# A change to a kernel

A Trainium2 kernel in raw Bass. Each change is traced through the code before it is run; then its result is given, and at the end why.

## The inputs

From the reference program:

~~~python
D_MODEL = 2048
BATCH = 1
SEQ = 256
DEPTH = 1
HEAD_DIM = 128
BRANCH_W = D_MODEL // 2
N_BRANCH = 3
NSA_HEADS = BRANCH_W // HEAD_DIM
NSA_KV_HEADS = NSA_HEADS // 4
NSA_GROUP = NSA_HEADS // NSA_KV_HEADS
CMP_BLOCK = 32
CMP_STRIDE = 16
SEL_BLOCK = 64
SEL_TOPK = 16
WINDOW = 512
Q_BLOCK = 128
SEL_QCHUNK = 16
SB_HEADS = BRANCH_W // HEAD_DIM
HG_DK = 128
HG_DV = 128
HG_HEADS = BRANCH_W // HG_DV
HG_CHUNK = 64
D_FF = 256 * ((8 * D_MODEL // 3 + 255) // 256)
CONV_W = 3
REL_BUCKETS = 32
REL_MAX_DIST = 128
EPS = 1e-6
NEG = -1e30
TINY = 1e-30
NSA_Q = NSA_HEADS * HEAD_DIM
NSA_KV = NSA_KV_HEADS * HEAD_DIM
NSA_GATE = 3 * NSA_HEADS
SB_W = SB_HEADS * HEAD_DIM
HG_KW = HG_HEADS * HG_DK
HG_VW = HG_HEADS * HG_DV
SPLIT_SIZES = (NSA_Q,) + (NSA_KV,) * 6 + (NSA_GATE,) + (SB_W,) * 3 + (HG_KW, HG_KW, HG_VW, HG_VW, N_BRANCH * D_MODEL)
IN_COLS = sum(SPLIT_SIZES)
N_HEADS = 4
BRANCH_WIDTH = N_HEADS * HEAD_DIM
N_BRANCHES = 4
DIFF_DIM = HEAD_DIM // 2
IDX_HEADS = 16
def setup_inputs(seed=0):
    out = dict(first_inputs(seed))
    for name, value in second_inputs(seed + 1).items():
        if name != "x":
            out[name + "_2"] = value
    return out
def setup_inputs(seed=0):
    import zlib
    import numpy as np
    out = dict(_drawn_inputs(seed))
    spreads = {}
    factors = {'norm_attn': 3.96,
     'nsa_q_gain': 8.0,
     'nsa_k_gain': 8.0,
     'cmp_pos': 8.0,
     'rel_bias': 7.347,
     'hg_norm_gain': 8.0,
     'norm_ffn': 4.158,
     'conv_b': 4.206,
     'diff_lq1_2': 64.0,
     'diff_lk1_2': 6.183,
     'diff_lq2_2': 42.048,
     'diff_lk2_2': 31.096,
     'diff_subln_w_2': 42.788,
     'norm_w_2': 3.713,
     'fox_b_f_2': 8.0}
    for name, (base, spread) in spreads.items():
        noise = np.random.default_rng([zlib.crc32(name.encode()), seed]).standard_normal(out[name].shape)
        drawn = base * np.exp(spread * noise) if base else spread * noise
        out[name] = jnp.asarray(drawn.astype(out[name].dtype))
    for name, factor in factors.items():
        out[name] = (out[name] * factor).astype(out[name].dtype)
    return out
~~~

## The kernel

This version passes the check below. Parts that the changes do not touch are left out, as marked.

~~~python
from contextlib import ExitStack
import math
import concourse.bass as bass
import numpy as np
from concourse import mybir
F32 = mybir.dt.float32
F32R = mybir.dt.float32r
I32 = mybir.dt.int32
ALU = mybir.AluOpType
ACT = mybir.ActivationFunctionType
AX = mybir.AxisListType.X
T = 256
P = 128
D = 2048
KT = D // P
HEADS = 8
KV = 2
HEADS2 = 4
# ... lines 19 to 21 left out
CMP_L = 32
IDX_HEADS = 16
TOPK = T // 4
EPS = 1e-6
# ... lines 26 to 42 left out
N_SB1 = 8
N_HG = 32
N_CW = 4
WOVEN = (0, 1, 0, 0, 1, 0)
# ... lines 47 to 71 left out
def use(n):
    if n < B_WOVEN + len(WOVEN):
        return n - WOVEN[:max(0, n - B_WOVEN)].count(0)
# ... lines 75 to 77 left out
def stream_index(n):
    if isinstance(n, int) and B_WOVEN <= n < B_WOVEN + len(WOVEN):
# ... lines 80 to 86 stand in the diff
C_GT = C_HGM + 7 * P
C_ROW = C_GT + P
N_CONST = C_ROW + 1
V_ATTN, V_FFN, V_N2, V_FIN = 0, 16, 32, 48
V_QG, V_KG, V_HG, V_SUB = 64, 65, 68, 69
V_CONV = 70
V_POS = V_CONV + 4 * 2 * FT
V_W2 = V_POS + 2 * CMP_L
V_BF = V_W2 + 2 * P
V_LAM = V_BF + HEADS2
N_VEC = V_LAM + 4
# ... lines 98 to 102 left out
def build(nc, wstream, xT_d, const_d, vec_d, tab_d, hot_d, out):
# ... lines 104 to 108 left out
    with ExitStack() as ctx:
        base = (nc.sbuf_base + 63) // 64 * 64
        TILE = T * 4
# ... lines 112 to 115 left out
        o_ar = o_hl + KT * TILE
        o_small = o_ar + 92 * TILE
        top = [o_small]
        def at(name, shape, offset, dt=F32):
            return nc.alloc_sbuf_tensor_at(name, shape, dt, offset=offset)
        def small(name, cols, dt=F32):
            t = at(name, [P, cols], top[0], dt)
            top[0] += (cols * 4 + 31) // 32 * 32
            return t
# ... lines 125 to 129 left out
        XR = at("XR", [P, KT, T], o_hh)
        A = at("arena", [P, 92, T], o_ar)
        SCR = at("scratch", [P, KT * T], o_ar + 76 * TILE)
        XT = at("XT", [P, KT, T], o_ar + 76 * TILE)
        GL = at("GL", [P, KT * T], o_hl)
        XT1 = A[:, 8:24, :]
        XT2 = A[:, 0:16, :]
# ... lines 137 to 143 stand in the diff
        ACTH, ACTL = ACTX[:, 0, :, :], ACTX[:, 1, :, :]
        cbuf = at("cbuf", [P, 2, 2, T], o_ar + 88 * TILE)
        YH = at("YH", [P, 16, T], o_ar + 40 * TILE, F32R)
        YL = at("YL", [P, 16, T], o_ar + 58 * TILE, F32R)
        XG = [XT, A[:, 72:88, :], GL[:, :].rearrange("p (k t) -> p k t", t=T), XT2]
        U_STEP = (16, 32, 36)
        UX = [at(f"UX{i}", [P, KT + d, T], o_ar + a * TILE, F32R) for i, (a, d) in enumerate(zip((40, 24, 8), U_STEP))]
        UH = [u[:, 0:KT, :] for u in UX]
        UL = [u[:, d:d + KT, :] for u, d in zip(UX, U_STEP)]
        NM = [XG[0], XG[1], A[:, 60:76, :], A[:, 40:56, :]]
# ... lines 154 to 159 stand in the diff
        gates = small("gates", T)
        gate6 = small("gate6", HEADS * 6)
        gtmp = small("gtmp", 64)
        sc = small("sc", 32)
        st = small("st", 32)
        kc = small("kc", 32)
        vc = small("vc", T)
        gl = small("gl", 64 * 5)
        fsig = [gates, vc]
        tm = small("tm", 2 * 32)
        lsf = small("lsf", 5 * 8)
        sel = small("sel", 24)
        top8 = small("top8", 16)
        lam = small("lam", 16)
        gring = [[SCR[:, 3072 + i * T:3072 + (i + 1) * T] for i in range(4)],
                 [A[:, 56, :], A[:, 57, :], gates[:, :], vc[:, :]]]
        assert top[0] <= nc.sbuf_usable_end, (top[0], nc.sbuf_usable_end)
# ... lines 177 to 183 stand in the diff
        def token_half(h):
            return slice(h * P, h * P + P)
# ... lines 186 to 194 left out
        def halves(bank):
            return bank.rearrange("p (c t) -> p t c", c=2)
        names = """gains_in ones_in const_in tab_in bias_rows bias_evac row_out bias_out
 sq_ready sq_sum acc_ready xg_ready xg_h xg_l f_taps hp_ready rstd_ready ss_ready ln_ready fin_out hh_ready h_ready
 fin_sq warm_zero hi_ready lo_ready hi_piece lo_piece x_high x_low gemm_done evac_done
 act_step dve_step g0_sig
 nsa_qk blk_f blk_h blk_l gelu_act gelu_dve
# ... lines 202 to 208 stand in the diff
 z_sig v2_t v2_done fox_mm tm_c fs_ln fs_ls fs_lb fs_bias
# ... lines 210 to 216 stand in the diff
        gate_in = [ctx.enter_context(nc.semaphore(f"gate_in{i}")) for i in range(3)]
        piece_in = [[ctx.enter_context(nc.semaphore(f"piece_in{n}{q}")) for q in range(3)] for n in range(3)]
# ... lines 219 to 221 left out
        class Step:
            def __init__(self, eng, sem):
                self.eng, self.sem, self.n, self.it, self.per = eng, sem, 0, 0, 0
            def mark(self, ins):
                ins.then_inc(self.sem, 1)
                self.n += 1
                return ins
            def hold(self):
                self.eng.wait_ge(self.sem, self.n + self.it * self.per)
            def link(self, ins):
                self.mark(ins)
# ... lines 233 to 271 left out
        def tiles(a, b):
            return A[:, a:b, :].rearrange("p a t -> p (a t)")
# ... lines 274 to 310 left out
        def _(sp):
            def load(n, slot):
                sp.dma_start(raw[slot][:, :], pick(wstream, stream_index(n))).then_inc(raw_in[slot], 16)
            def reload(n, slot, turn, i, j):
                sp.wait_ge(s["gemm_done"], n + 1)
                load(n + RING, slot)
            def spill(layer, first, u0):
                def body(n, slot, turn, i, j):
                    reload(n, slot, turn, i, j)
                    sp.wait_ge(s["evac_done"], i + (u0 + 1))
                    sp.dma_start(pick(gate_d, i + first), gring[layer][j % 4]).then_inc(gate_out[j % 4], 16)
                return body
            def load_x(a, b, sem):
                sp.dma_start(XT[:, a:b, :], xT_d[:, a:b, :]).then_inc(sem, 16)
            def load_piece(n, k):
                sp.dma_start(raw[n][:, fourth(k)], wstream[n][:, fourth(k)]).then_inc(piece_sem(n, k), 16)
            load_x(0, 2, x_in[0])
            sp.dma_start(vec[:, 0:V_QG], vec_d[:, 0:V_QG]).then_inc(s["gains_in"], 16)
# ... lines 329 to 335 left out
            load_piece(2, 2)
# ... lines 337 to 343 stand in the diff
            blocks(sp, RING, B_WOVEN - 2 * RING, reload)
            for n in range(B_WOVEN - RING, B_WOVEN + len(WOVEN) + 1):
                reload(n, n % RING, n // RING, 0, 0)
            blocks(sp, B_WOVEN + len(WOVEN) + 1, B_G - B_WOVEN - len(WOVEN) - 1, reload)
            blocks(sp, B_G, 2 * N_G, spill(0, 0, use(B_G)))
            blocks(sp, B_G0, B_G2 - B_G0, reload)
            blocks(sp, B_G2, 4 * N_G, spill(1, 2 * N_G, use(B_G2)))
            blocks(sp, B_Y2, N_BLOCKS - RING - B_Y2, reload)
            for k, (a, b) in enumerate(zip(OUT_AT, OUT_AT[1:])):
                sp.wait_ge(s["fin_out"], k + 1)
                sp.dma_start(out[P * a:P * b, :].rearrange("(k p) t -> p k t", p=P), NM[3][:, a:b, :]
                             ).then_inc(s["out_done"], 16)
            sp.wait_ge(s["out_done"], (len(OUT_AT) - 1) * 16)
# ... lines 357 to 439 left out
        def _(pe):
# ... lines 441 to 456 left out
            def project(n0, count, mh, ml, fresh=None):
                u0 = use(n0)
                def body(n, slot, turn, i, j):
                    pe.wait_ge(s["lo_ready"], n + 1)
                    u, bank = u0 + i, (u0 + j) % 2
# ... lines 462 to 502 left out
            def advance(count, fresh=None):
                project(at[0], count, hk, xk, fresh=fresh)
                at[0] += count
            def norm_sums(r):
                bank = sums[r]
                if r != 0:
# ... lines 509 to 515 stand in the diff
            def early(r, n0, began, count):
                for j in range(began, began + count):
# ... lines 518 to 523 left out
                    if j > (7 if r == 0 else 5):
                        pe.wait_ge(s["evac_done"], use(n0) + j - (7 if r == 0 else 5))
# ... lines 526 to 531 stand in the diff
            for i in range(N_WARM):
                pe.matmul(M[:, 5, 0:T], A[:, 20, 0:P], A[:, 20, :], start=True, stop=True)
            def piece(n, q):
                pe.wait_ge(*piece_done("lo", n, q))
# ... lines 536 to 546 left out
            for k in range(KT):
                if k % 8 == 0:
                    pe.wait_ge(*half_done("lo", k // 8))
# ... lines 550 to 563 left out
                ins = pe.matmul(gps[u % 2][0:56, :].rearrange("p (c t) -> p c t", c=2), whi[n % RING][:, k * P:k * P + 56], xk(k),
                                start=k == 0, stop=k == KT - 1)
# ... lines 566 to 578 stand in the diff
                j = b // 2
                for i in range(BT):
                    l = (b % 2) * BT + i
                    h = M[0:64, 0, j * P:(j + 1) * P]
                    pe.matmul(h, blkX[:, j, l, :], whi[n % RING][:, cols(i)], start=l == 0, stop=False)
                    ins = pe.matmul(h, blkX[:, j, l, :], wlo[n % RING][:, cols(i)], start=False, stop=l == CMP_L - 1)
# ... lines 585 to 612 left out
            pe.wait_ge(s["head_sq"], 2)
            pe.matmul(M[:, 0, 0:30], ones, gl[:, 0:30], start=True, stop=True).then_inc(s["head_ss"], 1)
# ... lines 615 to 618 left out
            pe.wait_ge(s["nsa_qk"], 1)
# ... lines 620 to 693 left out
            ins.then_inc(s["hgv_t"], 1)
            advance(1)
            for lv in range(8):
# ... lines 697 to 707 stand in the diff
                if lv:
                    pe.wait_ge(s["hg_a"], lv)
                for h in range(HEADS):
                    w = slice(h * P, h * P + P)
                    ins = pe.matmul(M[:, (4 if lv == 7 else 0) + h // 4, (h % 4) * P:(h % 4) * P + P], KS[:, w], QS[:, w],
                                    start=True, stop=True)
                ins.then_inc(s["hg_c"] if lv == 7 else s["hg_s"], 1)
            advance(1)
            pe.wait_ge(s["hg_a"], 8)
            pe.wait_ge(s["hg_cc"], 1)
            cross = tiles(16, 20)
            for h in range(HEADS):
                o, w = M[:, h // 2, (h % 2) * T:(h % 2) * T + T], slice(h * P, h * P + P)
                pe.matmul(o[:, 0:P], A[:, 60 + h, 0:P], AA0[:, w], start=True, stop=True)
                pe.matmul(o[:, P:T], A[:, 60 + h, 0:P], cross[:, w], start=True, stop=False)
                ins = pe.matmul(o[:, P:T], A[:, 60 + h, P:T], AA1[:, w], start=False, stop=True)
            ins.then_inc(s["hg_o"], 1)
# ... lines 725 to 731 stand in the diff
                pe.wait_ge(s["o_l"], n + 1)
                branch(B_Y + n * N_Y, OX[n % 2])
# ... lines 734 to 803 left out
            pe.matmul(M[:, 5, 0:2], ones, lam[:, 0:2], start=True, stop=True).then_inc(s["fox_mm"], 1)
# ... lines 805 to 846 left out
            for i in range(4 * HEADS2):
# ... lines 848 to 857 left out
                advance(1)
# ... lines 859 to 865 stand in the diff
                    pe.wait_ge(s["att_out"], HEADS + i)
# ... lines 867 to 900 left out
        def _(act):
            me = Step(act, s["act_step"])
            f = act.activation
            def split(n, slot, turn):
                act.wait_ge(raw_in[slot], (turn + 1) * 16)
                f(whi[slot][:, :], raw[slot][:, :], ACT.Copy).then_inc(s["hi_ready"], 1)
# ... lines 907 to 929 left out
            def advance(count):
                while count:
                    first, end, take = [x for x in stages if x[0] <= at[0] < x[1]][0]
                    n = min(count, end - at[0])
                    plain(at[0], n, take(at[0] - first))
                    at[0] += n
                    count -= n
            def root(r):
                act.preload_act_table_set("sqrt_and_others")
                act.wait_ge(s["ss_ready"], r + 1)
                f(rstd[:, :], sums[r], ACT.Sqrt, bias=cst[:, C_EPS:C_EPS + 1], scale=1.0 / D).then_inc(s["ln_ready"], 1)
            def high(r, k):
                act.wait_ge(s["hp_ready"], 4 * r + k + 1)
                c = slice(4 * k, 4 * k + 4)
                f(HH[:, c, :], NM[r][:, c, :], ACT.Copy).then_inc(s["hh_ready"], 1)
            def early_high(r, count, c):
                act.wait_ge(s["xg_ready"], count)
                f(UH[r][:, c, :], XG[r][:, c, :], ACT.Copy).then_inc(s["xg_h"], 1)
# ... lines 948 to 959 left out
            def high_piece(n, q):
                act.wait_ge(piece_sem(n, q), 16)
                f(whi[n][:, fourth(q)], raw[n][:, fourth(q)], ACT.Copy).then_inc(piece_done("hi", n, q)[0], 1)
# ... lines 963 to 979 left out
            for h in range(2):
                act.wait_ge(raw_in[3] if h else half_in, 16)
                c = slice(1024 * h, 1024 * h + 1024)
                f(whi[3][:, c], raw[3][:, c], ACT.Copy).then_inc(half_done("hi", h)[0], 1)
            def square(k):
                f(SQ[0][:, 4 * k:4 * k + 4, :], XT[:, 4 * k:4 * k + 4, :], ACT.Square).then_inc(s["sq_ready"], 1)
            square(0)
            square(1)
# ... lines 988 to 994 stand in the diff
            split(6, 2, 1)
            root(0)
            early(0, 0)
            at[0] = EARLY[0]
# ... lines 999 to 1017 stand in the diff
            f(tiles(18, 20), M[:, 3, :], ACT.Copy).then_inc(s["vt_done"], 1)
# ... lines 1019 to 1024 left out
            f(gl[:, 256:316], M[:, 5, 0:60], ACT.Copy).then_inc(s["gelu_act"], 1)
            advance(1)
            act.wait_ge(s["cmp_mm"], 4)
            me.link(f(kc[:, 0:30], M[:, 1, 0:30], ACT.Copy))
            f(vc[0:N_CMP, :], M[0:N_CMP, 1, 128:384], ACT.Copy)
            f(gl[:, 0:30], kc[:, 0:30], ACT.Square).then_inc(s["head_sq"], 1)
            advance(1)
            act.wait_ge(s["head_ss"], 2)
            me.link(f(gl[:, 64:94], M[:, 0, 0:30], ACT.Ln, bias=cst[:, C_EPS:C_EPS + 1], scale=1.0 / P))
            f(gl[:, 64:94], gl[:, 64:94], ACT.Exp, scale=-0.5).then_inc(s["head_rstd"], 1)
# ... lines 1035 to 1044 left out
            for h in range(HEADS):
# ... lines 1046 to 1049 left out
                f(PC.rearrange("p (t q) -> p t q", t=2), M[0:N_CMP, 4:6, SEG:512], ACT.Copy).then_inc(s["att_ptc"], 1)
# ... lines 1051 to 1054 left out
                f(A[:, h, :], M[:, 3, 0:T], ACT.Copy).then_inc(s["att_out"], 1)
            act.wait_ge(s["row_out"], 16)
            act.wait_ge(s["sbv_t"], 1)
            f(tiles(36, 44), M[:, 0:4, :].rearrange("p a b -> p (a b)"), ACT.Copy).then_inc(s["sbv_done"], 1)
# ... lines 1059 to 1069 left out
            for h in range(HEADS):
# ... lines 1071 to 1077 left out
                f(A[:, 20 + h, :], M[:, b + 1, 0:T], ACT.Copy).then_inc(s["sb_out"], 1)
# ... lines 1079 to 1083 left out
            me.mark(f(SCR[:, 0:2048], SCR[:, 0:2048], ACT.Exp, scale=-1.0))
            for t in range(2):
                ins = f(by_head(HK[:, t * HALF:(t + 1) * HALF]), heads_of(tiles(52, 60), t), ACT.Sigmoid, scale=-1.0)
            ins.then_inc(s["hg_k"], 1)
            advance(1)
            me.hold()
            f(SCR[:, 0:2048], SCR[:, 0:2048], ACT.Ln, bias=1.0).then_inc(s["hg_ln"], 1)
            act.wait_ge(s["hgv_t"], 1)
            f(tiles(60, 68), M[:, 0:4, :].rearrange("p a b -> p (a b)"), ACT.Copy).then_inc(s["hgv_done"], 1)
            advance(2)
            def decays(lv):
                m = 1 << lv
                act.wait_ge(s["hg_x0"], lv + 1)
                if lv == 7:
                    f(QS, HF[:, HALF:2 * HALF], ACT.Exp)
                else:
# ... lines 1100 to 1105 stand in the diff
                decays(lv)
                advance(HG_STEP - 1)
            act.wait_ge(s["hg_c"], 1)
            f(tiles(16, 20), M[:, 4:6, :].rearrange("p a b -> p (a b)"), ACT.Copy).then_inc(s["hg_cc"], 1)
# ... lines 1110 to 1112 left out
            for t in range(2):
                o = M[:, 0:4, :].rearrange("p a b -> p (a b)").rearrange("p (h t) -> p h t", t=T)
                ins = f(heads_of(tiles(44, 52), t), o[:, :, t * P:t * P + P], ACT.Copy)
# ... lines 1116 to 1122 stand in the diff
                      bias=cst[:, C_EPS:C_EPS + 1], scale=1.0 / P))
            advance(1)
            me.hold()
            f(tiles(36, 44), tiles(36, 44), ACT.Exp, scale=-0.5).then_inc(s["head_rstd"], 1)
            def operand(n):
# ... lines 1128 to 1132 left out
                f(OH[n % 2][:, :, :], A[:, o:o + 8, :], ACT.Copy).then_inc(s["o_h"], 1)
# ... lines 1134 to 1137 left out
            def merged_high(sem, done, mg, i, w):
                act.wait_ge(sem, done)
                f(HH[:, w * i:w * i + w, :], A[:, mg + w * i:mg + w * i + w, :], ACT.Copy).then_inc(s["mg_h"], 1)
# ... lines 1141 to 1174 left out
            def xg_high(n, bank, i, j, it):
                act.wait_ge(s["xg_ready"], i + 1)
                f(pick_tile(UH[1], i), pick_tile(XG[1], i), ACT.Copy).then_inc(s["xg_h"], 1)
# ... lines 1178 to 1195 left out
            def hi(pair, b):
                act.wait_ge(s["f_act"], pair + 1)
                dst = ACTH[:, pair, :] if isinstance(pair, int) else ACTH[:, bass.ds(pair, 1), :].rearrange("p o t -> p (o t)")
                f(dst, cbuf[:, b, 0, :], ACT.Copy).then_inc(s["f_hi"], 1)
# ... lines 1200 to 1226 left out
            f(SQ[2][:, 0:4, :], XR[:, 8:12, :], ACT.Square).then_inc(s["sq_ready"], 1)
            early_high(2, KT + 4, slice(12, 16))
            f(SQ[2][:, 4:8, :], XR[:, 12:16, :], ACT.Square).then_inc(s["sq_ready"], 1)
# ... lines 1230 to 1233 left out
            for r in range(2):
                act.wait_ge(s["v2_t"], r + 1)
                for i in range(2):
                    v = (8, 20, 32, 44)[2 * r + i]
                    f(tiles(v, v + 4), M[:, 2 * i:2 * i + 2, :].rearrange("p a b -> p (a b)"), ACT.Copy).then_inc(s["v2_done"], 1)
# ... lines 1239 to 1243 left out
            f(tmv[:, :, 16:20], M[:, 4, 0:64].rearrange("p (t c) -> p t c", t=2)[:, :, 16:20], ACT.Copy).then_inc(s["tm_c"], 1)
# ... lines 1245 to 1260 left out
            def y_high(b):
                act.wait_ge(s["y_f"], Y_ORDER.index(b) + 1)
                f(YH[:, 4 * b:4 * b + 4, :], A[:, 58 + 4 * b:62 + 4 * b, :], ACT.Copy).then_inc(s["y_h"], 1)
# ... lines 1264 to 1272 left out
            for i in range(4 * HEADS2):
# ... lines 1274 to 1276 left out
                f(SCR[:, 3072:3072 + SEG], M[:, 2, 0:SEG], ACT.Copy).then_inc(s["att_ptc"], 1)
# ... lines 1278 to 1281 left out
                f(A[:, b0 + i % HEADS2, :], M[:, 3, 0:T], ACT.Copy).then_inc(s["att_out"], 1)
# ... lines 1283 to 1285 left out
                        f(z_gate(b), z_tiles(b), ACT.Sigmoid).then_inc(s["z_sig"], 1)
                if i == 2 * HEADS2:
# ... lines 1288 to 1294 stand in the diff
                    f(SCR[:, 0:1024], M[:, 4:6, :].rearrange("p a b -> p (a b)"), ACT.Sqrt,
                      bias=cst[:, C_EPS:C_EPS + 1], scale=1.0 / P).then_inc(s["head_rstd"], 1)
# ... lines 1297 to 1321 left out
        def _(dve):
            me = Step(dve, s["dve_step"])
            tt, ts, stt = dve.tensor_tensor, dve.tensor_scalar, dve.scalar_tensor_tensor
            def split(n, slot, turn):
                dve.wait_ge(s["hi_ready"], n + 1)
                if isinstance(n, int) and n == N_NSA - 1:
                    w = whi[slot][:, :].rearrange("p (k c) -> p k c", c=P)
                    r = raw[slot][:, :].rearrange("p (k c) -> p k c", c=P)
                    tt(w[:, :, 32:56], r[:, :, 0:24], w[:, :, 0:24].bitcast(F32), ALU.subtract).then_inc(s["lo_ready"], 1)
                    return
                tt(wlo[slot][:, :], raw[slot][:, :], whi[slot][:, :].bitcast(F32), ALU.subtract).then_inc(s["lo_ready"], 1)
# ... lines 1333 to 1356 left out
            def woven(n, u0, i, j):
                k = n - B_WOVEN
                if WOVEN[k]:
                    dve.wait_ge(s["gemm_done"], n + 1)
                    join(tile(20 + N_SB1 - 1 + sum(WOVEN[:k])), gps[use(n) % 2][:, :]).then_inc(s["evac_done"], 1)
# ... lines 1362 to 1397 left out
            def advance(count):
                while count:
                    first, end, take = [x for x in stages if x[0] <= at[0] < x[1]][0]
                    n = min(count, end - at[0])
                    plain(at[0], n, use(at[0]), take(at[0] - first))
                    at[0] += n
                    count -= n
# ... lines 1405 to 1420 left out
            def low(r, k):
                dve.wait_ge(s["hh_ready"], 4 * r + k + 1)
                c = slice(4 * k, 4 * k + 4)
                tt(HL[:, c, :], NM[r][:, c, :], HH[:, c, :].bitcast(F32), ALU.subtract).then_inc(s["h_ready"], 1)
            def early_low(r, count, c):
                dve.wait_ge(s["xg_h"], count)
                tt(pick_tiles(UL[r], c), pick_tiles(XG[r], c), pick_tiles(UH[r], c).bitcast(F32), ALU.subtract).then_inc(s["xg_l"], 1)
# ... lines 1428 to 1455 left out
            def square_up(r, x, i):
                me.hold()
                me.link(tt(sqsum[:, :], sqsum[:, :], sqt[:, :], ALU.add))
                me.mark(tt(sqt[:, :], x, x, ALU.mult))
# ... lines 1460 to 1464 left out
            def no_squares():
                dve.memset(sqt[:, :], 0.0)
                me.mark(dve.memset(sqsum[:, :], 0.0))
# ... lines 1468 to 1476 stand in the diff
                c = fourth(q)
                tt(wlo[n][:, c], raw[n][:, c], whi[n][:, c].bitcast(F32), ALU.subtract).then_inc(piece_done("lo", n, q)[0], 1)
            def x_low(i):
                dve.wait_ge(*x_done("xg_h", "x_high", i))
                stt(UL[0][:, i, :], XT[:, i, :], gain(0, i), UH[0][:, i, :].bitcast(F32), ALU.mult, ALU.subtract
# ... lines 1482 to 1493 left out
            for h in range(2):
                dve.wait_ge(*half_done("hi", h))
                c = slice(1024 * h, 1024 * h + 1024)
                tt(wlo[3][:, c], raw[3][:, c], whi[3][:, c].bitcast(F32), ALU.subtract).then_inc(half_done("lo", h)[0], 1)
# ... lines 1498 to 1503 left out
            split(4, 0, 1)
            add_squares(2)
            add_squares(3)
            split(5, 1, 1)
# ... lines 1508 to 1510 left out
            split(6, 2, 1)
# ... lines 1512 to 1514 left out
            advance(4)
# ... lines 1516 to 1528 stand in the diff
                dst = blkF[:, j, :, 0:30].rearrange("p l (g n) -> p l g n", g=KV)
                for g in range(KV):
                    for lh in range(2):
                        view = src[:, g, 16 * lh:16 * lh + 16 * N_CMP].rearrange("p (n l) -> p l n", l=16)
# ... lines 1533 to 1543 stand in the diff
            me.link(tt(x, x, M[0:30, 0, 0:T], ALU.add))
            me.link(tt(x2, x, x, ALU.mult))
# ... lines 1546 to 1552 left out
            for c, (t, k) in enumerate(((1, 1), (1, 2), (0, 1), (0, 2), (1, 0), (0, 0))):
                if c == 5:
                    ins = ts(g6[:, :, c], gv[:, t, :, k], cst[:, C_ROW:C_ROW + 1], None, ALU.mult)
# ... lines 1556 to 1561 left out
            dve.wait_ge(s["head_rstd"], 2)
            stt(kc[:, 0:30], kc[:, 0:30], vec[:, V_KG:V_KG + 1], gl[:, 64:94], ALU.mult, ALU.mult).then_inc(s["cmp_ready"], 1)
# ... lines 1564 to 1566 left out
            def nsa_logits(h):
# ... lines 1568 to 1573 left out
                stt(sc[:, 16:23], M[:, 2, 16:23], SCALE, bt[:, T + 31:SEG:16], ALU.mult, ALU.add).then_inc(s["att_logit"], 1)
# ... lines 1575 to 1596 left out
            def logs(h):
# ... lines 1598 to 1600 left out
                tt(lm, lm, cst[:, C_SBM:C_SBM + SEG], ALU.mult).then_inc(s["sb_lm"], 1)
# ... lines 1602 to 1604 left out
            for h in range(HEADS):
                aa = sb_buf(h)[3]
                dve.wait_ge(s["sb_a"], h + 1)
                stt(aa, aa, 3e38, cst[:, C_SBM:C_SBM + SEG], ALU.min, ALU.mult).then_inc(s["sb_am"], 1)
# ... lines 1609 to 1616 left out
            dve.wait_ge(s["hg_ln"], 1)
# ... lines 1618 to 1621 left out
            def to_seam(lv):
# ... lines 1623 to 1628 left out
                ins.then_inc(s["hg_x0"], 1)
            to_seam(0)
            advance(1)
            for lv in range(8):
                m = 1 << lv
                if lv:
                    dve.wait_ge(s["hg_s"], lv)
                    to_seam(lv)
                    mask = cst[:, C_HGM + (lv - 1) * P:C_HGM + lv * P].bitcast(I32).unsqueeze(1).to_broadcast([P, HEADS, P])
                    dve.copy_predicated(by_head(AA0), mask, by_head(M[:, 0:2, :].rearrange("p a b -> p (a b)"))).then_inc(s["hg_a"], 1)
                    dve.wait_ge(s["hg_a"], lv)
                if lv == 7:
                    mask = C(C_GT).bitcast(I32).unsqueeze(1).to_broadcast([P, HEADS, P])
                    me.link(dve.copy_predicated(by_head(AA1), mask, by_head(AA0)))
                    tt(by_head(AA0), by_head(AA0), C(C_LE).unsqueeze(1).to_broadcast([P, HEADS, P]), ALU.mult).then_inc(s["hg_a"], 1)
                advance(1)
                if lv == 0:
                    dve.wait_ge(s["hg_k"], 1)
                    tt(SCR[:, 0:2048], HK, HQ, ALU.mult).then_inc(s["hg_kq"], 1)
                dve.wait_ge(s["hg_x1"], lv + 1)
                if lv == 7:
                    tt(KS, KS, HK[:, 0:HALF], ALU.mult)
                    tt(QS, QS, HQ[:, HALF:2 * HALF], ALU.mult).then_inc(s["hg_x2"], 1)
                else:
# ... lines 1653 to 1658 stand in the diff
                    for aa, b in ((AA0, 2), (AA1, 4)):
# ... lines 1660 to 1666 stand in the diff
            tt(tiles(44, 52), tiles(44, 52), tiles(68, 76), ALU.mult).then_inc(s["hg_out"], 1)
            dve.wait_ge(s["hg_out"], 1)
            def operand(n):
                o = (0, 20, 44)[n]
                dve.wait_ge(s["o_h"], n + 1)
                tt(OL[n % 2][:, :, :], A[:, o:o + 8, :], OH[n % 2][:, :, :].bitcast(F32), ALU.subtract).then_inc(s["o_l"], 1)
# ... lines 1673 to 1691 left out
            def merged_low(done, mg, i, w):
                dve.wait_ge(s["mg_h"], done)
                tt(HL[:, w * i:w * i + w, :], A[:, mg + w * i:mg + w * i + w, :],
                   HH[:, w * i:w * i + w, :].bitcast(F32), ALU.subtract).then_inc(s["mg_l"], 1)
            def residual(r, x):
                def take(n, u0, i, j):
# ... lines 1698 to 1701 left out
                    bank = gps[(u0 + j) % 2]
                    me.link(tt(d, d, bank[:, T:2 * T], ALU.add))
                    tt(d, d, bank[:, 0:T], ALU.add).then_inc(s["evac_done"], 1)
# ... lines 1705 to 1746 left out
            def taps(u, i, j, pair):
# ... lines 1748 to 1753 left out
                stt(c[:, 2:T], product[:, 0:T - 2], col(0), c[:, 2:T], ALU.mult, ALU.add).then_inc(s["f_taps"], 1)
# ... lines 1755 to 1763 left out
            def ffn_low(pair, b):
# ... lines 1765 to 1767 left out
                tt(l, cbuf[:, b, 0, :], h.bitcast(F32), ALU.subtract).then_inc(s["f_lo"], 1)
# ... lines 1769 to 1782 left out
            def down_tile(half, c):
# ... lines 1784 to 1787 left out
                d, bank = XR[:, 8 * half + c, :], down_bank(c)
                me.link(tt(d, d, bank[:, T:2 * T], ALU.add))
                tt(d, d, bank[:, 0:T], ALU.add).then_inc(s["xd_done"], 1)
# ... lines 1791 to 1824 left out
            lv = vec[:, V_LAM:V_LAM + 4].rearrange("p (a b) -> p a b", b=2)
            tt(lam[:, 0:2], lv[:, :, 0], lv[:, :, 1], ALU.mult).then_inc(s["lam_p"], 1)
# ... lines 1827 to 1829 left out
            tt(lsf[:, 0:8].rearrange("p (t h) -> p t h", t=2), tmv[:, :, 16:20],
               vec[:, V_BF:V_BF + 4].unsqueeze(1).to_broadcast([P, 2, 4]), ALU.add).then_inc(s["fs_ln"], 1)
# ... lines 1832 to 1838 left out
            stt(ls, lsf[:, 0:8], 0.0, lsf[:, 16:24], ALU.min, ALU.subtract).then_inc(s["fs_ls"], 1)
# ... lines 1840 to 1850 left out
            for h in range(HEADS2):
                o = M[:, h // 2, (h % 2) * T:(h % 2) * T + T]
                fb = foxb(h)
                stt(fb[:, 0:T], o, lsf[:, 36 + h:37 + h], mask[:, 0:T], ALU.add, ALU.add).then_inc(s["fs_bias"], 1)
                stt(fb[:, T:SEG], o[:, 0:P], lsf[:, 32 + h:33 + h], mask[:, T:SEG], ALU.add, ALU.add).then_inc(s["fs_bias"], 1)
            advance(1)
            acc = SCR[:, 768:768 + SEG]
            for h in range(IDX_HEADS):
# ... lines 1859 to 1866 left out
                stt(acc[:, T:SEG], r[:, T:SEG], w0, prev[:, T:SEG], ALU.mult, ALU.add).then_inc(s["ix_acc"], 1)
# ... lines 1868 to 1911 left out
            def y_low(b):
                dve.wait_ge(s["y_h"], Y_ORDER.index(b) + 1)
                w = slice(4 * b, 4 * b + 4)
                tt(YL[:, w, :], A[:, 58 + 4 * b:62 + 4 * b, :], YH[:, w, :].bitcast(F32), ALU.subtract).then_inc(s["y_l"], 1)
            logits(0)
            for i in range(4 * HEADS2):
# ... lines 1918 to 1922 left out
                for t, w in enumerate((slice(0, T), slice(T, SEG))):
                    ins = ts(E[:, w], E[:, w], st[:, 16 + t:17 + t], None, ALU.mult)
                if kind == 2:
                    me.link(ins)
                    for t, (a, b) in enumerate(((0, T), (T, SEG))):
# ... lines 1928 to 1933 stand in the diff
                if i in (HEADS2, HEADS2 + 1):
# ... lines 1935 to 1944 left out
                if i in (3 * HEADS2 + 1, 3 * HEADS2 + 2):
                    b = i - 3 * HEADS2 - 1
                    dve.wait_ge(s["head_rstd"], 4)
                    me.mark(dve.reciprocal(SCR[:, b * 512:b * 512 + 512], SCR[:, b * 512:b * 512 + 512]))
# ... lines 1949 to 1987 left out
            for h in range(2):
                w = token_half(h)
                me.mark(ts(d[:, w], d[:, w], gain(3, KT - 1), None, ALU.mult))
# ... lines 1991 to 1995 left out
            me.hold()
# ... lines 1997 to 2003 left out
def _constants():
# ... lines 2005 to 2011 stand in the diff
    c[:, C_LE:C_LE + P] = r <= q
    c[:, C_SBM:C_SBM + T] = r < np.arange(T)[None, :]
    c[:, C_SBM + T:C_SBM + SEG] = r < q
    for lv in range(7):
        m = 1 << lv
        c[:, C_HGM + lv * P:C_HGM + (lv + 1) * P] = (r // (2 * m) == q // (2 * m)) & (r // m != q // m)
    c[:, C_GT:C_GT + P] = r > q
    c[:, C_ROW] = i >= CMP_L - 1
    c[:, C_EPS] = EPS
# ... lines 2021 to 2034 left out
def kernel(**inputs):
# ... lines 2036 to 2072 left out
    vec = np.zeros((P, N_VEC), np.float32)
# ... lines 2074 to 2097 left out
    ins = {"wstream": stream, "xT": np.ascontiguousarray(a["x"][0].reshape(T, KT, P).transpose(2, 1, 0)),
           "consts": const, "vecs": vec, "tables": tab, "onehot": hot}
# ... lines 2100 to 2105 left out
~~~

## The check

Each version is built for the chip and then run in the instruction-level simulator with its race detector on. The run must end, and the outputs must be finite and agree with the reference within bounds. A version can fail by a data race, a semaphore race, a deadlock, NaN or inf, wrong values, a read of memory that it has not written, or a refusal by the build. The simulator fills memory that was never written with NaN and refuses most reads of bytes that still belong to an earlier tile. The race detector takes semaphore waits and drains, with what follows from them, as order. Queue order serves between TensorE's matmuls and transposes, except in the row-tile case below; on another engine it does not order a compute instruction's write after an earlier compute instruction's read, whatever the distance. It also counts as data races, when nothing orders them, two engines on one PSUM bank and 32-partition quadrant, reads included; two matmuls from different row tiles of one tiling mode into one bank and quadrant; and two Pool instructions in which different Q7 cores both read or both write the same 16 partitions, the cores being counted from each operand's start partition. A wait on an engine's compute instruction covers its earlier compute instructions. Most reads of SBUF or PSUM bytes last written under another tensor's name are refused, padding included.

## Change 1, to the kernel above

~~~diff
--- before.py
+++ after.py
@@ -80,7 +80,7 @@
         k = n - B_WOVEN
         return (B_WOVEN, B_SB2)[sum(WOVEN[:k])] if WOVEN[k] else B_CW + WOVEN[:k].count(0)
     return n
-C_ONES, C_EPS = 0, P
+C_EPS = 0
 C_ID = C_EPS + 1
 C_NEGGE, C_NEG1, C_LE, C_SBM = (C_ID + i * P for i in range(1, 5))
 C_HGM = C_SBM + SEG
@@ -137,7 +137,13 @@
         hot = A[:, 72:74, :].rearrange("p a b -> p (a b)")
         brow = A[:, 74:76, :].rearrange("p a b -> p (a b)")
         blkF = at("blkF", [P, 2, CMP_L, 32], o_ar + 60 * TILE)
-        blkX = at("blkX", [P, 2, CMP_L, 64], o_ar + 76 * TILE, F32R)
+        blkX = at("blkX", [P, 2, CMP_L, 64], o_ar + 40 * TILE, F32R)
+        SCRR = at("scratch_r", [P, KT * T], o_ar + 76 * TILE, F32R)
+        nsa_hi = at("nsa_hi", [P, 12 * T], o_ar + 28 * TILE, F32R)
+        diag_hi = at("diag_hi", [P, 8 * T], o_ar + 44 * TILE, F32R)
+        hg_hi = at("hg_hi", [P, 8 * T], o_ar + 28 * TILE, F32R)
+        hg_lo = at("hg_lo", [P, 8 * T], o_ar + 36 * TILE, F32R)
+        diff_hi = at("diff_hi", [P, 4 * T], o_ar + 4 * TILE, F32R)
         OX = [at(f"OX{i}", [P, 16, T], o_ar + a * TILE, F32R) for i, a in ((0, 28), (1, 0))]
         OH, OL = [x[:, 0:8, :] for x in OX], [x[:, 8:16, :] for x in OX]
         ACTX = at("ACTX", [P, 2, FT, T], o_ar, F32R)
@@ -154,6 +160,7 @@
         SQ = [A[:, 24:40, :], None, A[:, 24:32, :]]
         cst = small("cst", N_CONST)
         vec = small("vec", N_VEC)
+        ones_r = small("ones_r", P, F32R)
         tab = small("tab", N_BROW)
         btile = [small(f"btile{i}", SEG) for i in range(2)]
         rstd = small("rstd", T)
@@ -177,7 +184,7 @@
         sqsum, sqt = gates, vc
         def C(c, n=P):
             return cst[:, c:c + n]
-        ones, ident = C(C_ONES), C(C_ID)
+        ones, ident = ones_r[:, :].bitcast(F32), C(C_ID)
         gps = [ctx.enter_context(nc.psum_tensor(f"gemm{i}", [P, 512], F32)) for i in range(2)]
         M = ctx.enter_context(nc.psum_tensor("mix", [P, 6, 512], F32))
         OUT_AT = (0, 1, 2, 4, 8, 12, KT)
@@ -202,7 +209,7 @@
  cmp_ready cmp_mm vt_done gexp gate_ready
  bias_in0 bias_in1
  sb_q sbv_t sbv_done sb_z sb_lg sb_lm sb_r sb_a sb_am sb_o sb_out
- hg_ln hg_k hg_kq hg_d hgv_t hgv_done hg_x0 hg_x1 hg_x2 hg_s hg_a hg_c hg_cc
+ hg_ln hg_k hg_kq hg_kl hg_d hgv_t hgv_done hg_x0 hg_x1 hg_x2 hg_s hg_a hg_c hg_cc
  hg_o hg_ge hg_out
  o_h o_l y_second g_sig y_done y2_out y2_sum mg_h mg_l x_back x_saved
  c_id f_exp f_act f_hi f_lo dn_tile xd_done x2_saved x2_back
@@ -210,7 +217,7 @@
  ik_copied ix_s ix_r ix_acc lam_p lam_e
  y_f y_h y_l out_done
  att_s att_logit att_max att_exp att_p att_pt att_ptc att_o att_out
- head_sq head_ss head_rstd""".split()
+ head_sq sum_hi head_ss head_rstd""".split()
         s = {n: ctx.enter_context(nc.semaphore(n)) for n in names}
         x_in = [ctx.enter_context(nc.semaphore(f"x_in{i}")) for i in range(5)]
         gate_out = [ctx.enter_context(nc.semaphore(f"gate_out{i}")) for i in range(4)]
@@ -337,7 +344,6 @@
             load_piece(2, 3)
             sp.dma_start(raw[3][:, 0:1024], wstream[3][:, 0:1024]).then_inc(half_in, 16)
             sp.dma_start(raw[3][:, 1024:2048], wstream[3][:, 1024:2048]).then_inc(raw_in[3], 16)
-            sp.dma_start(cst[:, 0:C_ID], const_d[:, 0:C_ID]).then_inc(s["ones_in"], 16)
             blocks(sp, 0, RING, reload)
             sp.dma_start(vec[:, V_QG:], vec_d[:, V_QG:]).then_inc(s["const_in"], 16)
             sp.dma_start(cst[:, C_ID:], const_d[:, C_ID:]).then_inc(s["const_in"], 16)
@@ -509,7 +515,7 @@
                     pe.wait_ge(s["acc_ready"], r)
                     ins = pe.matmul(bank, ones, sqsum[:, :], start=True, stop=r != 2)
                 if r in (0, 2):
-                    pe.wait_ge(s["ones_in"], 16)
+                    pe.wait_ge(s["ones_in"], 1)
                     pe.wait_ge(s["sq_sum"], 5 if r == 0 else 8)
                     ins = pe.matmul(bank, ones, SQ[r][:, 0, :], start=r == 0, stop=True)
                 ins.then_inc(s["ss_ready"], 1)
@@ -526,6 +532,9 @@
                     for k in range(KT):
                         ins = mm2(early_bank(r, j), cols(k), UH[r][:, k, :], ux(r, k), n % RING, k == 0, k == KT - 1)
                     ins.then_inc(s["gemm_done"], 1)
+            def sum_parts(bank, hi, lo):
+                pe.matmul(bank, ones_r[:, :], hi, start=True, stop=False)
+                return pe.matmul(bank, ones_r[:, :], lo, start=False, stop=True)
             def turn(ps, src, n=P, p0=0):
                 return pe.transpose(ps, src, ident[p0:p0 + n, p0:p0 + n])
             pe.wait_ge(s["warm_zero"], 1)
@@ -566,13 +575,15 @@
             ins.then_inc(s["gemm_done"], 1)
             at[0] += 1
             pe.wait_ge(s["const_in"], 32)
-            advance(2)
+            advance(3)
             pe.wait_ge(s["head_sq"], 1)
             for b in range(6):
-                ins = pe.matmul(M[:, b, :], ones, SCR[:, b * 512:(b + 1) * 512], start=True, stop=True)
+                c = slice(b * 512, (b + 1) * 512)
+                ins = sum_parts(M[:, b, :], nsa_hi[:, c], SCRR[:, c])
             ins.then_inc(s["head_ss"], 1)
-            advance(N_SB1 - 3)
+            advance(N_SB1 - 4)
             pe.wait_ge(s["blk_l"], 2)
+            pe.wait_ge(s["head_rstd"], 1)
             for b in range(N_CW):
                 n = at[0]
                 pe.wait_ge(s["lo_ready"], n + 1)
@@ -697,11 +708,12 @@
                 if lv == 0:
                     advance(HG_STEP - 1)
                     pe.wait_ge(s["hgv_done"], 1)
-                    pe.wait_ge(s["hg_kq"], 1)
+                    advance(2)
+                    pe.wait_ge(s["hg_kl"], 1)
                     for b in range(4):
-                        ins = pe.matmul(M[:, 2 + b, :], ones, SCR[:, b * 512:(b + 1) * 512], start=True, stop=True)
+                        c = slice(b * 512, (b + 1) * 512)
+                        ins = sum_parts(M[:, 2 + b, :], diag_hi[:, c], SCRR[:, c])
                     ins.then_inc(s["hg_d"], 1)
-                    advance(2)
                 else:
                     advance(HG_STEP)
                 pe.wait_ge(s["hg_x2"], lv + 1)
@@ -725,7 +737,8 @@
             advance(3)
             pe.wait_ge(s["head_sq"], 3)
             for b in range(4):
-                ins = pe.matmul(M[:, b, :], ones, tiles(36 + 2 * b, 38 + 2 * b), start=True, stop=True)
+                c = slice(b * 512, (b + 1) * 512)
+                ins = sum_parts(M[:, b, :], hg_hi[:, c], hg_lo[:, c])
             ins.then_inc(s["head_ss"], 1)
             advance(B_Y - at[0])
             for n in range(3):
@@ -859,7 +872,8 @@
                 if i == 3 * HEADS2:
                     pe.wait_ge(s["head_sq"], 4)
                     for b in range(2):
-                        ins = pe.matmul(M[:, 4 + b, :], ones, SCR[:, b * 512:b * 512 + 512], start=True, stop=True)
+                        c = slice(b * 512, (b + 1) * 512)
+                        ins = sum_parts(M[:, 4 + b, :], diff_hi[:, c], SCRR[:, c])
                     ins.then_inc(s["head_ss"], 1)
                 pe.wait_ge(s["att_ptc"], HEADS + i + 1)
                 if i:
@@ -988,7 +1002,7 @@
             split(4, 0, 1)
             square(2)
             square(3)
-            act.wait_ge(s["ones_in"], 16)
+            act.wait_ge(s["ones_in"], 1)
             split(5, 1, 1)
             act.wait_ge(s["bias_rows"], 1)
             f(brow[0:N_BROW, :], M[0:N_BROW, 0, :], ACT.Copy).then_inc(s["bias_evac"], 1)
@@ -999,19 +1013,18 @@
             advance(N_NSA - EARLY[0])
             act.wait_ge(s["const_in"], 32)
             act.wait_ge(s["evac_done"], use(B_SB))
-            f(SCR[:, 0:2048], tiles(0, 8), ACT.Square)
-            f(SCR[:, 2048:2560], tiles(12, 14), ACT.Square)
-            f(SCR[:, 2560:3072], tiles(16, 18), ACT.Square).then_inc(s["head_sq"], 1)
-            advance(3)
+            f(nsa_hi[:, 0:2048], tiles(0, 8), ACT.Square)
+            f(nsa_hi[:, 2048:2560], tiles(12, 14), ACT.Square)
+            f(nsa_hi[:, 2560:3072], tiles(16, 18), ACT.Square).then_inc(s["sum_hi"], 1)
+            advance(4)
+            for j in range(2):
+                act.wait_ge(s["blk_f"], j + 1)
+                f(blkX[:, j, :, 0:32], blkF[:, j, :, :], ACT.Copy).then_inc(s["blk_h"], 1)
             act.wait_ge(s["head_ss"], 1)
             me.link(f(SCR[:, 0:3072], M[:, :, :].rearrange("p a b -> p (a b)"), ACT.Ln,
                       bias=cst[:, C_EPS:C_EPS + 1], scale=1.0 / P))
             f(SCR[:, 0:3072], SCR[:, 0:3072], ACT.Exp, scale=-0.5).then_inc(s["head_rstd"], 1)
-            advance(2)
-            for j in range(2):
-                act.wait_ge(s["blk_f"], j + 1)
-                f(blkX[:, j, :, 0:32], blkF[:, j, :, :], ACT.Copy).then_inc(s["blk_h"], 1)
-            advance(N_SB1 - 6 + len(WOVEN))
+            advance(N_SB1 - 5 + len(WOVEN))
             e = SCR[0:30, 2 * T:3 * T]
             act.wait_ge(s["cmp_mm"], 1)
             f(tiles(14, 16), M[:, 2, :], ACT.Copy)
@@ -1100,6 +1113,8 @@
                     f(qs(m), seconds(HF, m), ACT.Exp)
                 f(KS, KS, ACT.Exp).then_inc(s["hg_x1"], 1)
             decays(0)
+            act.wait_ge(s["hg_kq"], 1)
+            f(diag_hi[:, :], SCR[:, 0:2048], ACT.Copy).then_inc(s["sum_hi"], 1)
             advance(HG_STEP)
             for lv in range(1, 8):
                 advance(1)
@@ -1116,7 +1131,8 @@
             me.mark(ins)
             advance(1)
             me.hold()
-            f(tiles(36, 44), tiles(44, 52), ACT.Square).then_inc(s["head_sq"], 1)
+            f(tiles(36, 44), tiles(44, 52), ACT.Square)
+            f(hg_hi[:, :], tiles(44, 52), ACT.Square).then_inc(s["sum_hi"], 1)
             advance(2)
             act.wait_ge(s["head_ss"], 3)
             me.mark(f(tiles(36, 44), M[:, 0:4, :].rearrange("p a b -> p (a b)"), ACT.Ln,
@@ -1288,7 +1304,8 @@
                     y_high(0)
                 if i == 3 * HEADS2 - 1:
                     act.wait_ge(s["att_out"], HEADS + 3 * HEADS2)
-                    f(SCR[:, 0:1024], tiles(24, 28), ACT.Square).then_inc(s["head_sq"], 1)
+                    f(SCR[:, 0:1024], tiles(24, 28), ACT.Square)
+                    f(diff_hi[:, :], tiles(24, 28), ACT.Square).then_inc(s["sum_hi"], 1)
                 if i == 3 * HEADS2:
                     y_high(3)
                     act.wait_ge(s["head_ss"], 4)
@@ -1468,9 +1485,14 @@
             def summed(r):
                 me.hold()
                 tt(sqsum[:, :], sqsum[:, :], sqt[:, :], ALU.add).then_inc(s["acc_ready"], 1)
+            def rest(dst, src, hi, n):
+                dve.wait_ge(s["sum_hi"], n)
+                return tt(dst, src, hi.bitcast(F32), ALU.subtract)
             def max_rows(dst, src):
                 return dve.tensor_reduce(dst, src, AX, ALU.max)
             dve.memset(A[:, 20, :], 0.0).then_inc(s["warm_zero"], 1)
+            dve.memset(ones_r[:, :], 1.0)
+            dve.memset(cst[:, C_EPS:C_EPS + 1], EPS).then_inc(s["ones_in"], 1)
             dve.wait_ge(s["gains_in"], 16)
             def low_piece(n, q):
                 dve.wait_ge(*piece_done("hi", n, q))
@@ -1516,13 +1538,13 @@
             dve.wait_ge(s["const_in"], 32)
             tt(sel[:, :], ident[:, 0:24], ident[:, 32:56], ALU.add)
             dve.memset(blkF[:, :, :, 30:32], 0.0)
-            advance(3)
-            dve.wait_ge(s["head_rstd"], 1)
-            for a, b, g in ((0, 8, V_QG), (12, 14, V_KG + 1), (16, 18, V_KG + 2)):
-                o = {0: 0, 12: 2048, 16: 2560}[a]
-                ins = stt(tiles(a, b), tiles(a, b), vec[:, g:g + 1], SCR[:, o:o + (b - a) * T], ALU.mult, ALU.mult)
-            ins.then_inc(s["nsa_qk"], 1)
-            dve.wait_ge(s["nsa_qk"], 1)
+            advance(1)
+            tt(SCR[:, 0:2048], tiles(0, 8), tiles(0, 8), ALU.mult)
+            tt(SCR[:, 2048:2560], tiles(12, 14), tiles(12, 14), ALU.mult)
+            me.mark(tt(SCR[:, 2560:3072], tiles(16, 18), tiles(16, 18), ALU.mult))
+            advance(1)
+            me.hold()
+            rest(SCRR[:, 0:3072], SCR[:, 0:3072], nsa_hi[:, :], 1).then_inc(s["head_sq"], 1)
             advance(1)
             for j in range(2):
                 src = tiles(8 + 2 * j, 10 + 2 * j).rearrange("p (g t) -> p g t", g=KV)
@@ -1533,11 +1555,18 @@
                         pos = vec[:, V_POS + j * CMP_L + 16 * lh:V_POS + j * CMP_L + 16 * lh + 16]
                         ins = tt(dst[:, 16 * lh:16 * lh + 16, g, :], view, pos.unsqueeze(2).to_broadcast([P, 16, N_CMP]), ALU.add)
                 ins.then_inc(s["blk_f"], 1)
-            advance(1)
+            advance(2)
             for j in range(2):
                 dve.wait_ge(s["blk_h"], j + 1)
                 tt(blkX[:, j, :, 32:64], blkF[:, j, :, :], blkX[:, j, :, 0:32].bitcast(F32), ALU.subtract).then_inc(s["blk_l"], 1)
-            advance(N_SB1 - 6 + len(WOVEN))
+            advance(2)
+            dve.wait_ge(s["head_rstd"], 1)
+            for a, b, g in ((0, 8, V_QG), (12, 14, V_KG + 1), (16, 18, V_KG + 2)):
+                o = {0: 0, 12: 2048, 16: 2560}[a]
+                ins = stt(tiles(a, b), tiles(a, b), vec[:, g:g + 1], SCR[:, o:o + (b - a) * T], ALU.mult, ALU.mult)
+            ins.then_inc(s["nsa_qk"], 1)
+            dve.wait_ge(s["nsa_qk"], 1)
+            advance(N_SB1 - 7 + len(WOVEN))
             x, x2, e, G = (SCR[0:30, i * T:(i + 1) * T] for i in range(4))
             dve.wait_ge(s["gemm_done"], B_WOVEN + len(WOVEN))
             me.link(dve.tensor_copy(x, M[32:62, 0, 0:T]))
@@ -1653,6 +1682,8 @@
                     tt(ks(m), ks(m), firsts(HK, m), ALU.mult)
                     tt(qs(m), qs(m), seconds(HQ, m), ALU.mult).then_inc(s["hg_x2"], 1)
                     me.link(tt(seconds(HF, m), seconds(HF, m), seams(m), ALU.add))
+                if lv == 0:
+                    rest(SCRR[:, 0:2048], SCR[:, 0:2048], diag_hi[:, :], 2).then_inc(s["hg_kl"], 1)
                 advance(HG_STEP - 1 if lv else HG_STEP)
                 if lv == 0:
                     dve.wait_ge(s["hg_d"], 1)
@@ -1660,7 +1691,9 @@
                         ins = tt(by_head(aa), by_head(M[:, b:b + 2, :].rearrange("p a b -> p (a b)")),
                                  ident.unsqueeze(1).to_broadcast([P, HEADS, P]), ALU.mult)
                     me.link(ins)
-            advance(5)
+            advance(3)
+            rest(hg_lo[:, :], tiles(36, 44), hg_hi[:, :], 3).then_inc(s["head_sq"], 1)
+            advance(2)
             dve.wait_ge(s["hg_ge"], 1)
             dve.wait_ge(s["head_rstd"], 3)
             me.link(stt(tiles(44, 52), tiles(44, 52), vec[:, V_HG:V_HG + 1], tiles(36, 44), ALU.mult, ALU.mult))
@@ -1928,6 +1961,8 @@
                         ins = stt(E[:, a:b], E[:, SEG + a:SEG + b], st[:, 18 + t:19 + t], E[:, a:b], ALU.mult, ALU.add)
                 ins.then_inc(s["att_p"], 1)
                 advance(2)
+                if i == 3 * HEADS2:
+                    rest(SCRR[:, 0:1024], SCR[:, 0:1024], diff_hi[:, :], 4).then_inc(s["head_sq"], 1)
                 if i + 1 < 4 * HEADS2:
                     logits(i + 1)
                 advance(1)
@@ -2005,7 +2040,6 @@
     c = np.zeros((P, N_CONST), np.float32)
     i = np.arange(P)
     r, q = i[:, None], i[None, :]
-    c[:, C_ONES:C_ONES + P] = 1.0
     c[:, C_ID:C_ID + P] = r == q
     c[:, C_NEGGE:C_NEGGE + P] = -1.0 * (r >= q)
     c[:, C_NEG1:C_NEG1 + P] = -1.0
~~~

### Trace

1. Hunks, in order.
- Constants: `C_ONES` goes and `C_EPS = 0`.
- Buffers: `blkX` moves from arena tile 76 to 40. New F32R names are `SCRR` (76..92), `nsa_hi` (28..40), `diag_hi` (44..52), `hg_hi` (28..36), `hg_lo` (36..44), `diff_hi` (4..8) and `ones_r`.
- `ones` becomes a bitcast of `ones_r`. Semaphores `hg_kl` and `sum_hi` are new.
- SP: the ones DMA is removed.
- PE: the `ones_in` wait is 1; `sum_parts` is added; NSA advances go 2 + (N_SB1-3) to 3 + (N_SB1-4), with a new `head_rstd` wait; HG level 0, HG norm and diff sums use two matmuls per bank.
- ACT: squares go into the hi buffers with `sum_hi`; the blkX copies move before `head_ss`; advances change.
- DVE: `rest`, memsets of `ones_r` and EPS, squares, rest, moved `nsa_qk` block, changed advances, three more rests.
- Host: the ones columns are removed.

2. Constants. Who writes `cst[:, C_EPS]` before ACT's `root(0)`? DVE: `dve.memset(cst[:, C_EPS:C_EPS + 1], EPS).then_inc(s["ones_in"], 1)`, after the `ones_r` memset. ACT waits `ones_in` 1 before `split(5, 1, 1)`, ahead of `root(0)`. PE waits 1 before its r = 0 matmul with ones. The remaining DMA starts at `C_ID` = 1, so column 0 has one writer. That place holds.

3. Operand forms and names. `rest` reads `SCR` (written as scratch by DVE) and writes `SCRR`; PE reads `SCRR`; ACT next writes `SCR` and DVE reads `SCR`. `nsa_hi` is written and read under its own name. Each `sum_parts` pair is F32R by F32R, 512 columns, one bank, start then stop. Names and bank size agree.

4. NSA sums, values of `sum_hi`: ACT gives 1 (nsa), 2 (diag), 3 (hg), 4 (diff); the DVE waits are 1, 2, 3, 4. `head_sq` is now incremented by DVE for nsa, by ACT for kc (PE waits 2), by DVE for hg (3) and diff (4). The kc square follows cmp work that comes after PE's NSA sums, and those sums waited on 1, so the increments are ordered.

5. Space of `nsa_hi` 28..40 against the SB tiles. The woven join writes `tile(20 + N_SB1 - 1 + sum(WOVEN[:k]))`: k = 1 gives 27, k = 4 gives 28. Is tile 28 overwritten while PE reads `nsa_hi`? The join waits `gemm_done` n+1 for a block issued after the sums, and PE finishes matmuls in program order, as the Trainium skill's TensorE page says. Covered. `blkX` at 40..56 and its readers come later than the early GEMM on `UH[0]`; `blkF` at 60..76 already lay over the rest of that pair.

6. Block counts between the first SB block and the end of the woven part. All three engines walk one block list; the woven part has len(WOVEN) = 6 blocks and N_SB1 = 8.
- PE before: 2 + 5 = 7, then its CW loop with the woven blocks. PE after: 3 + 4 = 7.
- ACT before: 3 + 2 + (8-6+6 = 8) = 13. ACT after: 4 + (8-5+6 = 9) = 13.
- DVE before: 3 + 1 + 1 + 8 = 13.
- DVE after: `advance(1)`, squares, `advance(1)`, rest, the unchanged `advance(1)`, blk_f, `advance(2)`, blk_l, `advance(2)`, nsa_qk, `advance(N_SB1 - 7 + len(WOVEN))` = 7. Total 1+1+1+2+2+7 = 14.

The disagreement needs resolving. Seven plain SB blocks (tiles 20..26, since the first woven one is 27) plus 6 gives 13, ending at B_WOVEN + 6. The next DVE line, `dve.wait_ge(s["gemm_done"], B_WOVEN + len(WOVEN))`, fits 13. After the five smaller advances DVE has already done 7, so only 6 remain, yet it takes 7.

7. What does the fourteenth block demand? It is block n = B_WOVEN+6. The DVE step of a block pairs a low split, which waits `hi_ready` n'+1 for a block ahead, with evacuation after `gemm_done` n+1; `plain` itself is in left-out lines, but `split` shows `dve.wait_ge(s["hi_ready"], n + 1)`. The matching high split comes from ACT's own step of the same block. ACT stands at 13 blocks there and then does cmp work: `act.wait_ge(s["cmp_mm"], 1)`, the gelu with `e = SCR[0:30, 2 * T:3 * T]`, and `gelu_act`; only then does it advance again.

8. Does ACT need DVE before that advance? The gelu input is built by DVE: `me.link(dve.tensor_copy(x, M[32:62, 0, 0:T]))`, then x + M, x2 = x*x, with `e` and `G` next to them, and a semaphore `gelu_dve` exists. All of it sits after the DVE advance of 7. ACT's exact wait is in left-out lines, but `e` is ACT's function of a DVE product, and `gl[:, 256:316]` from `M[:, 5, 0:60]` follows the gelu layer. So ACT waits for DVE's x chain, while DVE waits in block 14 for ACT's `hi_ready` of that step. Neither can move.

9. Could a later count absorb it? Within the diff no later DVE advance before the gelu is shortened; HG's `advance(5)` becomes 3 + 2 and the diff part keeps its 2 and 1. The extra block stays, so every later DVE step up to any absolute resync also runs one block early, with the same kind of cross wait.

10. Is there an earlier stop? PE's three SB blocks need evacuations from DVE's first advances, and DVE's rest needs only `sum_hi` 1, given by ACT before `advance(4)`. ACT then waits `blk_f` 2, which DVE gives after three blocks, and `head_ss` 1, which PE gives after three blocks. PE waits `head_rstd` 1 after seven, and ACT gives it after four. DVE waits `head_rstd` after seven. No cycle up to here.

11. HG and diff, briefly. At HG level 0 PE does `advance(2)` before waiting `hg_kl`; DVE's rest comes before its `advance(HG_STEP)`. ACT copies `diag_hi` after `hg_kq` 1, which DVE gives before its `hg_x1` wait. What occupied tiles 44..52 before is in left-out lines. `hg_lo` is an in-place subtract over 36..44. For diff, ACT's `sum_hi` 4 comes at i = 11, DVE's rest at i = 12 and PE's sum at i = 12, before `att_ptc` for that i; DVE has given `att_p` already. No cycle is visible.

12. Weighing. The buffer and name changes hold where lines are printed. The DVE count of 14 against 13 on ACT is independent of schedule and comes before any HG or diff doubt. It should stop the run at the compressed-key gelu, with DVE in an extra block step and ACT waiting for DVE. An index failure in the stage list at build is a lesser possibility. The forecast is a deadlock.

Verdict before the run: it deadlocks (chance of passing: 7 in 100).

### Result

The version was refused by the build.

~~~text
AssertionError: memset: ap has dtype dt.float32r, which MEMSET cannot write (the compiler back end fails NEFF generation with NCC_IXCG864, an ISA check); memset a float32 bitcast of the access pattern instead, ap.bitcast(dt.float32), which fills it with the constant's float32 bits (a float32r matmul truncates the low 12 mantissa bits of whatever the tile holds)
  line 2137, in kernel: build(nc, *aps, out)
  line 1338, in build: @block.vector
  line 1494, in _: dve.memset(ones_r[:, :], 1.0)
~~~

## Trying a fix

The message, raised at 1494 through 1338 and 2137, says that MEMSET cannot write dtype float32r. The change allocates `ones_r` with `F32R`, and `dve.memset(ones_r[:, :], 1.0)` passes that dtype on. The repair has to write the same bytes as float32 and keep the F32R name for `sum_parts`; 1.0 has zero low mantissa bits, so truncation leaves it intact. No other printed memset has an F32R destination. The stopped build had not reached the count of step 6. Before the change DVE advances 3 + 1 + 1 + 8 = 13 blocks, afterwards 1 + 1 + 1 + 2 + 2 + 7 = 14, while ACT stays at 13. Shortening the last advance to 6 restores 13 and leaves every new placement alone.

~~~diff
--- before.py
+++ after.py
@@ -1492,5 +1492,5 @@
                 return dve.tensor_reduce(dst, src, AX, ALU.max)
             dve.memset(A[:, 20, :], 0.0).then_inc(s["warm_zero"], 1)
-            dve.memset(ones_r[:, :], 1.0)
+            dve.memset(ones_r[:, :].bitcast(F32), 1.0)
             dve.memset(cst[:, C_EPS:C_EPS + 1], EPS).then_inc(s["ones_in"], 1)
             dve.wait_ge(s["gains_in"], 16)
@@ -1567,5 +1567,5 @@
             ins.then_inc(s["nsa_qk"], 1)
             dve.wait_ge(s["nsa_qk"], 1)
-            advance(N_SB1 - 7 + len(WOVEN))
+            advance(N_SB1 - 8 + len(WOVEN))
             x, x2, e, G = (SCR[0:30, i * T:(i + 1) * T] for i in range(4))
             dve.wait_ge(s["gemm_done"], B_WOVEN + len(WOVEN))
~~~

The float32 view is the form that the message asks for, and both matmul forms then read the same tensor. With 13 blocks DVE again meets the wait on `gemm_done` where it did before. The risk lies in what the refusal hid: left-out bounds of the block stages, earlier users of the new buffers' tiles, and the order of DVE's squares after its evacuations. The printed waits look sound, so a pass is somewhat likelier than not. Chance of passing: 62 in 100.

The patched version passed the check.

The run confirms that the float32 view lifts the refusal and that the two hunks together pass the check; the patched version was not run on a chip. The patch cures the fault for the check and gives up no part of the change and no overlap. The second hunk is not proven by itself: neither the memset hunk alone nor the surplus block was run. No other printed memset needs mending.

## Why change 1 failed

The rule comes from the message: a memset may not write an access pattern of dtype float32r, and a tensor's slice keeps the dtype that the tensor was allocated with. Before the change the ones arrived by DMA as columns of the F32 tensor `cst`, so no memset met an F32R name. The count of blocks plays no part in this message.

On a chip. The build refuses this version, so no program exists and nothing reaches a chip.

The trace in hindsight. Step 2 went wrong. It named "the `ones_r` memset" only as a predecessor of the EPS memset, asked about the order of `ones_in`, and closed with "That place holds." That `dve.memset` may write an F32R operand was assumed. Step 3, on operand forms, covered `rest` and `sum_parts` and skipped the memset. Its account of `rest` also fits only the NSA and HG level 0 calls: the HG norm call reads `tiles(36, 44)` and writes `hg_lo`, and in the diff part ACT, not DVE, writes the `SCR` squares; neither slip bears on the refusal. Step 5 gives `blkF` as tiles 60..76, but its 2 * 32 * 32 float32 columns fill 8 tiles, 60..68, so it lies over a part of `UL[0]` (56..72) and not over all the rest of that pair; this too has no part in the refusal.

The count in step 6, 14 on DVE against 13 on ACT, is right, and the patched version removes exactly that block. Steps 7 and 8 went further than the print: ACT's wait on DVE's gelu chain is in left-out lines, so the deadlock was likely at most and was never put to a run. Step 12 ranked it first, although a refusal by the build comes before any run.

To carry over. When a change fills an F32R tensor with a memset, check the dtype of the memset's access pattern before any question of order: it needs the float32 bitcast, and without it the build refuses the kernel.
